# Two-layer encoder with feed-forward blocks, latent attention and causal convolution

A Trainium2 kernel in Tile, and a series of changes to it. Each change is traced through the code, then its result is given.

The kernel runs `L = 2` layers on activations held feature-major in `x`, with S = 512 tokens along the free dimension; `mm3` builds most large products from high and low float32r parts in three passes. `ffn` walks `CHUNKS`: the first chunk uses plain products, the later ones call `pair`, which forms gate and up projections from seven block products over the operands in `X`, and, for the later chunks but the last, `down` adds the result to `x`. `mix` computes a causal convolution branch and an eight-head attention branch whose stages are staggered by `ORDER`, and projects both with `wo`. Tiles come from rotating pools (`ring` 35, `tmps` 5, `psum` 7 under tag "ps"); a tile takes its slot at its first write, in code order within its tag. The framework derives the waits from tile accesses, and `issue_after` adds ordering edges.

## The inputs

The reference program's inputs, by name, type and shape:

~~~text
x: float32 [1, 512, 1024]
ffn1_norm: float32 [2, 1024]
ffn1_w_gate: float32 [2, 1024, 2816]
ffn1_w_up: float32 [2, 1024, 2816]
ffn1_w_down: float32 [2, 2816, 1024]
mix_norm: float32 [2, 1024]
w_in: float32 [2, 1024, 1696]
q_latent_norm: float32 [2, 384]
w_uq: float32 [2, 384, 768]
kv_latent_norm: float32 [2, 256]
w_ukv: float32 [2, 256, 1024]
q_norm: float32 [2, 96]
k_norm: float32 [2, 96]
conv_w: float32 [2, 31, 512]
conv_b: float32 [2, 512]
conv_ln_g: float32 [2, 512]
conv_ln_b: float32 [2, 512]
w_out: float32 [2, 1024, 1024]
ffn2_norm: float32 [2, 1024]
ffn2_w_gate: float32 [2, 1024, 2816]
ffn2_w_up: float32 [2, 1024, 2816]
ffn2_w_down: float32 [2, 2816, 1024]
post_norm: float32 [2, 1024]
~~~

## The kernel

This version passes the check below. Parts that the changes do not touch are left out, as marked.

~~~python
from contextlib import ExitStack, nullcontext
import concourse.bass as bass
import concourse.tile as tile
from concourse import mybir
from concourse._compat import with_exitstack
FP = mybir.dt.float32
FR = mybir.dt.float32r
BF = mybir.dt.bfloat16
I32 = mybir.dt.int32
AF = mybir.ActivationFunctionType
ALU = mybir.AluOpType
AX = mybir.AxisListType
P = 128
D = 1024
S = 512
L = 2
KD = D // P
NT = S // P
H = 8
DN = 64
DR = 32
DQ = DN + DR
DV = 64
QL = 384
KVL = 256
CW = 512
CK = 31
F = 2816
NF = F // P
EPS = 1e-6
WC = 1024
HS = S // 2
RING = 35
WIDE = 6
NP = 3
NC = 2
CHUNKS = ((0, 2), (2, 5), (5, 8), (8, 11))
CONV = "DAAD"
AHEAD = 2
PAUSE = 16
SEQ = "q0 R c1 q1 q2 qo k kt tt uq uk c2 c3"
POOLW = "wo"
QFOLD = 0
GLUP = 0
EARLY = "s"
PRELOAD = 1
E1 = 0
YP = 1
E2 = 2
E3 = 3
WOG = 3
WAKE = 10
KS = (0, 2, 4, 6, 1, 3, 5, 7)
WOP = 4
EVP = "DAD"
ORDER = "t0s1p3v4o5"
JOINED = ("b21", "t3", "t4")
VECS = [("g1", 8), ("gm", 8), ("g2", 8), ("gp", 8), ("gql", 3), ("gkl", 2),
        ("cw", 4 * CK), ("cb", 4), ("lg", 4), ("lb", 4), ("gq", 1), ("gk", 1)]
VOFF = {}
_o = 0
for _n, _w in VECS:
    VOFF[_n] = (_o, _w)
    _o += _w
VN = _o
CCOS, CSIN, CID = 0, 64, 128
CN = 256
@with_exitstack
def encoder_kernel(ctx: ExitStack, tc: tile.TileContext, xT, consts, vecs, rgain, wgu1, wd1, wdq1,
                   wcv, wql, wkl, wuq, wkv, wout, wgu2, wd2, wdq2, out):
    nc = tc.nc
    PSUM = bass.MemoryType.PSUM
    cpool = ctx.enter_context(tc.tile_pool(name="const", bufs=1))
    ring = ctx.enter_context(tc.tile_pool(name="ring", bufs=RING))
    tmps = ctx.enter_context(tc.tile_pool(name="tmps", bufs=5))
    wpool = ctx.enter_context(tc.tile_pool(name="w", bufs=4))
    small = ctx.enter_context(tc.tile_pool(name="small", bufs=2))
    psum = ctx.enter_context(tc.tile_pool(name="psum", bufs=7, space=PSUM))
    uid = [0]
    def nm(s):
        uid[0] += 1
        return f"{s}{uid[0]}"
    def slot(dt=FP, w=S):
        return ring.tile([P, w], dt, tag="r", name=nm("r"))
    def tmp(w=S, dt=FP):
        return tmps.tile([P, w], dt, tag="t", name=nm("t"))
    def bank():
        return psum.tile([P, S], FP, tag="ps", name=nm("ps"))
    def tiny(tag, w, dt=FP):
        return small.tile([P, w], dt, tag=tag, name=nm(tag))
    V, A, G, T = nc.vector, nc.scalar, nc.gpsimd, nc.tensor
    x = cpool.tile([P, KD, S], FP, name="x")
    cst = cpool.tile([P, CN], FP, name="cst")
    vec = cpool.tile([P, L, VN], FP, name="vec")
    rg = cpool.tile([P, L, 2, DR], FP, name="rg")
    first_gain = cpool.tile([P, KD], FP, name="first_gain")
    A.dma_start(out=first_gain, in_=vecs[:, 0, VOFF["g1"][0]:VOFF["g1"][0] + KD])
    nc.sync.dma_start(out=x[:, 0, :], in_=xT[0])
    ident = cst[:, CID:CID + P]
    ones = cpool.tile([P, P], FP, name="ones")
    V.memset(ones, 1.0)
    A.activation(tiny("pre", 1), ones[:, 0:1], AF.Silu)
    awake = bank()
    for _ in range(WAKE):
        T.matmul(awake[:, 0:P], ones, ones, start=True, stop=True)
    minus_half = cpool.tile([P, H], FP, name="minus_half")
    V.memset(minus_half, -0.5)
    onesm = cpool.tile([P, P], FP, name="onesm")
    V.memset(onesm, 1.0 / CW)
    mrow = cpool.tile([P, P], BF, name="mrow")
    V.memset(mrow, 0.0)
    V.memset(mrow[0:1, 0:64], 1.0)
    mneg = cpool.tile([P, 64], BF, name="mneg")
    V.memset(mneg, 0.0)
    V.memset(mneg[0:1, :], -1e30)
    def vv(l, name):
        o, w = VOFF[name]
        return vec[:, l, o:o + w]
    def load_w(src, w, kind=""):
        raw = wpool.tile([P, WC], FP, tag="raw", name=nm("raw"), bufs=3)
        nc.sync.dma_start(out=raw[:, :w], in_=src)
        hi = wpool.tile([P, WC], FR, tag="wh", name=nm("wh"))
        order["cast"] = A.copy(hi[:, :w], raw[:, :w]).ins
        lo = low()
        if kind == "sum":
            A.activation(lo[:, :w], raw[:, :w], AF.Copy, scale=-1.0)
            G.dma_start(out=lo[:, :w], in_=src, accum_op=ALU.add)
            return hi, lo
        (G if kind in POOLW.split() else V).tensor_tensor(lo[:, :w], raw[:, :w], hi[:, :w].bitcast(FP),
                                                          ALU.subtract)
        return hi, lo
    def low():
        return wpool.tile([P, WC], FR, tag="wl", name=nm("wl"))
    order = {}
    def mm3(o, lh, ll, rh, rl, first, last, free=False):
        T.matmul(o, lh, rh, start=first, stop=False, skip_group_check=free)
        T.matmul(o, lh, rl, start=False, stop=False, skip_group_check=free)
        order["mm"] = T.matmul(o, ll, rh, start=False, stop=last, skip_group_check=free).ins
        return order["mm"]
    def split(src, made=slot):
        hi, lo = made(FR), made(FR)
        order["high"] = A.copy(hi, src).ins
        order["evicted"] = V.tensor_tensor(lo, src, hi.bitcast(FP), ALU.subtract).ins
        return hi, lo
    def split_scaled(src, scale, w=S, p=P):
        hi, lo = slot(FR, w), slot(FR, w)
        order["split"] = A.activation(hi[:p], src, AF.Copy, scale=scale).ins
        V.scalar_tensor_tensor(lo[:p], src, scale, hi[:p].bitcast(FP), ALU.mult, ALU.subtract)
        return hi, lo
    def rsqrt(y, ve):
        return G.tensor_tensor(y, ve, minus_half[:, 0:y.shape[1]], ALU.pow).ins
    class Stats:
        def __init__(self):
            self.acc = self.tail = None
        def add(self, src, scale=1.0, last=False, eng=None, apart=False):
            if self.acc is None:
                self.acc = slot()
                A.activation(self.acc, src, AF.Square, scale=scale)
                return
            sq = tmp()
            A.activation(sq, src, AF.Square, scale=scale)
            if apart:
                self.tail = sq
                return
            (eng or (V if last else G)).tensor_tensor(self.acc, self.acc, sq, ALU.add)
        def sums(self):
            ps = bank()
            parts = [self.acc] + ([self.tail] if self.tail is not None else [])
            for part in parts:
                for t in range(NT):
                    order["sums"] = T.matmul(ps[:, t:t + 1], part[:, t * P:(t + 1) * P], ones[:, 0:1],
                                             start=part is self.acc and (t == 0 or len(parts) == 1),
                                             stop=part is parts[-1], skip_group_check=len(parts) > 1).ins
            return ps[:, 0:NT]
        def token(self, n):
            self.ve = small.tile([P, NT], FP, tag="vtok", name=nm("vtok"), bufs=4)
            V.tensor_scalar(self.ve, self.sums(), 1.0 / n, EPS, ALU.mult, ALU.add)
            r = small.tile([P, NT], FP, tag="rtok", name=nm("rtok"), bufs=4)
            rsqrt(r, self.ve)
            return r
    def spread(r):
        dg = tmp()
        V.tensor_tensor(dg.rearrange("p (t j) -> p t j", t=NT),
                        ident[:, None, :].to_broadcast([P, NT, P]),
                        r[:, :, None].to_broadcast([P, NT, P]), ALU.mult)
        ps = bank()
        order["spread"] = T.matmul(ps, ones, dg, start=True, stop=True).ins
        return ps
    def spread_sb(r):
        ps = spread(r)
        R = slot()
        A.copy(R, ps)
        return R
    def group(o, w, rhs, ks, n, ts=slice(0, S)):
        for k in ks:
            c = slice(k * P, (k + 1) * P)
            order["product"] = mm3(o, w[0][:, c], w[1][:, c], rhs[k][0][:, ts], rhs[k][1][:, ts], k == 0, k == n - 1)
    def groups(srcs, rhs, ws=None):
        ws = ws or [load_w(src, WC) for src in srcs]
        os = [bank() for _ in srcs]
        for ks in (range(KD - 1), range(KD - 1, KD)):
            for o, w in zip(os, ws):
                group(o, w, rhs, ks, KD)
        return os
    def split_into(q, src, w=WC):
        hi = wpool.tile([P, WC], FR, tag="wh", name=nm("wh"))
        A.copy(hi[:, :w], src[:, :w])
        lo = low()
        order["lo"] = V.tensor_tensor(lo[:, :w], src[:, :w], hi[:, :w].bitcast(FP), ALU.subtract).ins
        return hi, lo
    def ffn(l, gx, norm, wgu, wd, wdq, gain, done, w0=None, halved=KD):
        with tc.tile_pool(name="f", bufs=4) as fpool:
            ffn_body(fpool, l, gx, norm, wgu, wd, wdq, gain, done, w0, halved)
    def ffn_body(fpool, l, gx, norm, wgu, wd, wdq, gain, done, w0, halved):
        def quarter():
            return fpool.tile([P, WC], FP, tag="fr", name=nm("fr"), bufs=4)
        def late():
            return wpool.tile([P, WC], FP, tag="raw", name=nm("raw"), bufs=3)
        def wide(t):
            return t.rearrange("p (j t) -> p j t", j=2)
        def quarters(w, n, first=False):
            a = quarter(), quarter() if first else late(), quarter(), quarter()
            for q in range(4):
                nc.sync.dma_start(out=a[q][:, :n], in_=w[q])
            return *a, late()
        def plain(os, ws, ks):
            for gu, o in enumerate(os):
                for k in ks if o is not None else ():
                    w = ws[k % 2]
                    c = slice(gu * 512 + k // 2 * P, gu * 512 + (k // 2 + 1) * P)
                    mm3(o, w[0][:, c], w[1][:, c], gx[k][0], gx[k][1], k == 0, k == KD - 1)
        def plain_first(os, ws):
            for k in KS:
                for gu, o in enumerate(os):
                    w = ws[k % 2]
                    c = slice(gu * 512 + k // 2 * P, gu * 512 + (k // 2 + 1) * P)
                    mm3(o, w[0][:, c], w[1][:, c], gx[k][0], gx[k][1], k == KS[0], k == KS[-1])
        def plain_out(os, R):
            t = tmp()
            V.tensor_tensor(t, os[0], R, ALU.mult)
            s = tmp()
            A.activation(s, t, AF.Silu)
            u = tmp()
            V.tensor_tensor(u, os[1], R, ALU.mult)
            V.tensor_tensor(u, u, s, ALU.mult)
            return split(u)
        def after(name):
            return tc.issue_after(order[name]) if name in order else nullcontext()
        X = {n: [] for n in ("b11", "b21", "b22", "t1", "t2", "t3", "t4")}
        def operands(R):
            def joined(src):
                both = fpool.tile([P, 2, S], FR, tag="xj", name=nm("xj"), bufs=WIDE)
                A.copy(both[:, :, 0:HS], src)
                V.tensor_tensor(both[:, :, HS:S], src, both[:, :, 0:HS].bitcast(FP), ALU.subtract)
                return both
            def halved(src, own=False):
                hi, lo = (fpool.tile([P, S], FR, tag="xs", name=nm("xs"), bufs=2) if own else slot(FR)
                          for _ in range(2))
                h3, l3 = (v.rearrange("p (j t) -> p j t", j=2) for v in (hi, lo))
                A.copy(h3, src)
                V.tensor_tensor(l3, src, h3.bitcast(FP), ALU.subtract)
                return hi, lo
            def diff(a, b, op=ALU.subtract):
                t = tmp().rearrange("p (j t) -> p j t", j=2)
                V.tensor_tensor(t, a, b, op)
                return t
            for i in range(2):
                e, o = wide(quarter()), wide(quarter())
                for j in range(2):
                    for par, t in ((0, e), (1, o)):
                        m = 4 * i + 2 * j + par
                        V.scalar_tensor_tensor(t[:, j], x[:, m, :], gain[:, m:m + 1], R, ALU.mult, ALU.mult)
                        yield
                b11, b12, b21, b22 = (v[:, :, h * HS:(h + 1) * HS] for v in (e, o) for h in range(2))
                for n, src in (("b11", b11), ("b21", b21)):
                    X[n].append((joined if n in JOINED else halved)(src))
                    yield
                t3 = diff(b12, b22)
                yield
                t2 = diff(t3, b11)
                yield
                X["t2"].append((joined if "t2" in JOINED else halved)(t2))
                yield
                X["t3"].append((joined if "t3" in JOINED else halved)(t3))
                yield
                t1 = diff(b11, b12)
                yield
                X["t1"].append((joined if "t1" in JOINED else halved)(t1))
                yield
                t4 = diff(b21, t2, ALU.add)
                yield
                X["t4"].append((joined if "t4" in JOINED else halved)(t4))
                yield
                X["b22"].append(halved(b22, i == 1))
                yield
        def product(o, w, n, start, stop):
            with tc.issue_after(order["pe"]):
                for gu in range(2):
                    for k in range(4):
                        hi, lo = X[n][k // 2]
                        t = slice(k % 2 * HS, (k % 2 + 1) * HS)
                        c = slice(gu * 512 + k * P, gu * 512 + (k + 1) * P)
                        last = mm3(o[:, gu * HS:(gu + 1) * HS], w[0][:, c], w[1][:, c], hi[:, t], lo[:, t],
                                   start and gu == 0 and k == 0, stop and k == 3, True)
            order["pe"] = last
        def product_joined(os, w, n, start):
            with tc.issue_after(order["pe"]):
                for gu, o in enumerate(os):
                    for k in range(4):
                        both = X[n][k // 2][:, k % 2]
                        c = slice(gu * 512 + k * P, gu * 512 + (k + 1) * P)
                        T.matmul(o, w[0][:, c], both, start=start and k == 0, stop=False, skip_group_check=True)
                        last = T.matmul(o[:, 0:HS], w[1][:, c], both[:, 0:HS], start=False, stop=k == 3,
                                        skip_group_check=True).ins
            order["pe"] = last
        def parts(os):
            return [(slice(gu * HS, (gu + 1) * HS), o[:, 0:HS], o[:, HS:S]) for gu, o in enumerate(os)]
        def copied(o, src):
            A.copy(o, src)
            return o
        def subtracted(w, src, n=WC):
            lo = fpool.tile([P, WC], FR, tag="ls", name=nm("ls"), bufs=2)
            A.activation(lo[:, :n], src[:, :n], AF.Copy, scale=-1.0)
            G.dma_start(out=lo[:, :n], in_=w, accum_op=ALU.add)
            return lo
        def summed(w, src, n=WC, lo=None):
            lo = subtracted(w, src, n) if lo is None else lo
            hi = wpool.tile([P, WC], FR, tag="wh", name=nm("wh"))
            A.copy(hi[:, :n], src[:, :n])
            return hi, lo
        def pair(p, quartered):
            a11, a12, a21, a22, s3 = quarters(wgu[l, p], WC, p == CHUNKS[0][1])
            bx, by, bz = bank(), (bank(), bank()), (bank(), bank())
            product(bx, split_into("a11", a11), "b11", True, True)
            a = copied(tmp(), bx)
            product_joined(by, summed(wgu[l, p, 1], a12), "b21", True)
            with after("first"):
                V.tensor_tensor(s3, a11, a21, ALU.add)
                V.tensor_tensor(a21, a21, a22, ALU.add)
                V.tensor_tensor(a11, a11, a21, ALU.add)
                V.tensor_tensor(a12, a12, a11, ALU.add)
            s = tmp()
            for c, main, rest in parts(by):
                V.tensor_tensor(a[:, c], a[:, c], main, ALU.add)
                V.tensor_tensor(a[:, c], a[:, c], rest, ALU.add)
                if c.start == 0:
                    A.activation(s[:, 0:HS], a[:, 0:HS], AF.Silu)
            V.tensor_tensor(s[:, 0:HS], s[:, 0:HS], a[:, HS:S], ALU.mult)
            product(bx, split_into("s2", a11), "t2", False, True)
            r2 = wide(fpool.tile([P, WC], FP, tag="e", name=nm("e"), bufs=1))
            copied(r2[:, 0], bx)
            product_joined(bz, split_into("s3", s3), "t3", True)
            d = tmp()
            for c, main, rest in parts(bz):
                A.copy(d[:, c], main)
                V.tensor_tensor(d[:, c], d[:, c], rest, ALU.add)
            product(bx, split_into("s1", a21), "t1", False, True)
            copied(r2[:, 1], bx)
            order["first"] = V.tensor_tensor(r2[:, 1], d, r2[:, 1], ALU.subtract).ins
            product_joined(bz, summed(wgu[l, p, 3], a22), "t4", False)
            for c, main, rest in parts(bz):
                V.tensor_tensor(r2[:, 0, c], main, r2[:, 0, c], ALU.subtract)
                V.tensor_tensor(r2[:, 0, c], rest, r2[:, 0, c], ALU.add)
            s2 = tmp()
            s2v = s2.rearrange("p (h t) -> p h t", h=2)
            A.activation(s2v, r2[:, :, 0:HS], AF.Silu)
            V.tensor_tensor(s2v, s2v, r2[:, :, HS:S], ALU.mult)
            product(bx, split_into("s4", a12), "b22", False, True)
            A.activation(s[:, HS:S], bx[:, 0:HS], AF.Silu)
            V.tensor_tensor(s[:, HS:S], s[:, HS:S], bx[:, HS:S], ALU.mult)
            if not quartered:
                return [split(s), split(s2)]
            h0, h1 = slice(0, HS), slice(HS, S)
            b = slot(FR)
            A.copy(b[:, h0], s[:, h0])
            V.tensor_tensor(b[:, h1], s[:, h0], b[:, h0].bitcast(FP), ALU.subtract)
            b2 = split(s2)
            u, v = fpool.tile([P, S], FP, tag="u", name=nm("u"), bufs=1), tmp()
            V.tensor_tensor(u[:, h0], s[:, h1], s2[:, h1], ALU.subtract)
            order["u0"] = V.tensor_tensor(u[:, h1], u[:, h0], s[:, h0], ALU.subtract).ins
            V.tensor_tensor(v[:, h0], s[:, h0], s[:, h1], ALU.subtract)
            V.tensor_tensor(v[:, h1], s2[:, h0], u[:, h1], ALU.add)
            us = split(u)
            order["u"] = order["evicted"]
            vs = split(v)
            order["v"], order["vh"] = order["evicted"], order["high"]
            return [{"b11": (b[:, h0], b[:, h1]), "b21": [w[:, h0] for w in b2], "b22": [w[:, h1] for w in b2],
                     "t3": [w[:, h0] for w in us], "t2": [w[:, h1] for w in us],
                     "t1": [w[:, h0] for w in vs], "t4": [w[:, h1] for w in vs]}]
        def down(act, chunk):
            n = 2 * NP * P
            for g in range(2):
                a11, a12, a21, a22, s3 = quarters(wdq[l, g, chunk], n)
                px, py, pz = bank(), bank(), bank()
                def times(o, src, name, start, q=None, lo=None):
                    hi, lo = split_into(name, src, n) if q is None else summed(wdq[l, g, chunk, q], src, n, lo)
                    with tc.issue_after(order["pe"]):
                        for k in range(NP):
                            for i in range(2):
                                c = slice((i * NP + k) * P, (i * NP + k + 1) * P)
                                last = mm3(o[:, i * HS:(i + 1) * HS], hi[:, c], lo[:, c], *act[k][name],
                                           start and k == 0 and i == 0, k == NP - 1, True)
                    order["pe"] = last
                def add(row, h, o, sign):
                    v = x[:, 4 * g + 2 * (1 - row):4 * g + 2 * (1 - row) + 2, h * HS:(h + 1) * HS]
                    return V.scalar_tensor_tensor(v, o.rearrange("p (m t) -> p m t", m=2), 0.5 * sign, v, ALU.mult,
                                                  ALU.add).ins
                times(px, a11, "b11", True)
                with after("u0"):
                    add(0, 0, px, 1)
                times(py, a12, "b21", True, 1)
                with after("u"):
                    add(0, 0, py, 1)
                with after("first") if g else nullcontext():
                    V.tensor_tensor(s3[:, :n], a11[:, :n], a21[:, :n], ALU.add)
                with after("first"):
                    V.tensor_tensor(a21[:, :n], a21[:, :n], a22[:, :n], ALU.add)
                    V.tensor_tensor(a11[:, :n], a11[:, :n], a21[:, :n], ALU.add)
                times(px, a11, "t2", False)
                order["second"] = add(1, 0, px, -1)
                with after("second" if g == 0 else "first"):
                    V.tensor_tensor(a12[:, :n], a12[:, :n], a11[:, :n], ALU.add)
                lo = subtracted(wdq[l, g, chunk, 3], a22, n)
                with after("u"):
                    times(pz, s3, "t3", True)
                add(1, 1, pz, 1)
                with after("v"), after("vh"):
                    times(px, a21, "t1", False)
                    order["first"] = add(1, 1, px, -1)
                    times(pz, a22, "t4", False, 3, lo)
                    add(1, 0, pz, 1)
# ... lines 432 to 435 left out
        def scaled(os, R):
            nonlocal steps
            steps = operands(R)
            for o in os:
                act.append(plain_out(o, R))
        def advance(n):
            for _ in range(n):
                next(steps, None)
        for p0, p1 in CHUNKS:
# ... lines 445 to 447 left out
            for p in range(p0, p1):
                if p == 0:
                    os = []
                    for r in range(2):
# ... lines 452 to 462 left out
                        else:
                            plain(os[r], ws, range(KD - 1))
                            plain(os[r], ws, range(KD - 1, KD))
                            if not w0:
                                R = norm()
                    if not w0:
                        scaled(os, R)
                elif p < CHUNKS[0][1]:
                    for r in range(2):
                        ws = [load_w(wgu[l, p, 2 * r + q], WC) for q in range(2)]
                        o = [bank(), bank()]
                        if w0 and not r:
                            with tc.issue_after(order["mm"]):
                                plain(o[:1], ws, KS[:KD // 4])
                            with tc.issue_after(order["mm"]):
                                R = norm()
# ... lines 479 to 524 left out
    def gained(l, name, gx, g=None):
        g = vv(l, name) if g is None else g
        def f(m):
            gx.append(split_scaled(x[:, m, :], g[:, m:m + 1]))
        return f
    def mix(l, gx, norm, done):
        with tc.tile_pool(name="k", bufs=4) as kpool:
            mix_body(kpool, l, gx, norm, done)
    def mix_body(kpool, l, gx, norm, done):
        u, order = [], {}
        def kept(dt=FP):
            return kpool.tile([P, S], dt, tag="m", name=nm("m"), bufs=2 * WIDE)
        ys = [None if kind == "D" else kpool.tile([P, S], FP, tag="y", name=nm("y"), bufs=2) for kind in CONV]
        def glu(pa, pg):
            tg = tmp()
            V.tensor_tensor(tg, pg, R, ALU.mult)
            sg = tmp()
            order["gate"] = A.activation(sg, tg, AF.Sigmoid).ins
            ta = tmp()
            V.tensor_tensor(ta, pa, R, ALU.mult)
            uc = kept()
            (G if GLUP else V).tensor_tensor(uc, ta, sg, ALU.mult)
            u.append(uc)
        def conv_in(c):
            pp = []
            for j in range(2):
                ps = bank()
                group(ps, load_w(wcv[l, 2 * c + j], WC, f"c{c}"), gx, range(KD), KD)
                pp.append(ps)
            glu(*pp)
        gql, gkl = vv(l, "gql"), vv(l, "gkl")
        KW = KVL + DR
# ... lines 557 to 561 left out
        q = kpool.tile([P, NT, H, DQ], FP, tag="q", name=nm("q"), bufs=1)
        kn = kpool.tile([P, NT, H, DQ], FP, tag="kn", name=nm("kn"), bufs=1)
        cq, wkl_, sk, ckc, ratio = (tiny(n, NT) for n in ("cq", "wkl", "sk", "ckc", "ratio"))
        ssh = small.tile([P, NT, H], FP, tag="ssh", name=nm("ssh"))
        ssk = small.tile([P, NT, H], FP, tag="ssk", name=nm("ssk"))
        def latent_q(j):
            ps = bank()
            group(ps, load_w(wql[l, j], WC, "q"), gx, range(KD), KD)
            pq.append(ps)
        def latent_q_out():
            for j in range(3):
                cqT.append(split_scaled(pq[j], gql[:, j:j + 1]))
                stq.add(pq[j])
# ... lines 575 to 593 left out
        for side in range(2):
            tb = small.tile([P, 4, NT, 16], FP, tag=f"tab{side}", name=nm("tab"), bufs=1)
# ... lines 596 to 613 left out
        def turn_latent_k():
            for j in range(2):
                ps = bank()
                for t in range(NT):
                    T.transpose(ps[:, t * P:(t + 1) * P], ckl[t // 2][:, t % 2, j * P:(j + 1) * P], ident)
                ckT.append(split_scaled(ps, gkl[:, j:j + 1]))
            rope(cke[:, :, None, :], tabs[1], 1)
# ... lines 621 to 632 left out
        def queries():
            wq = [load_w(wuq[l, :, k * 768:(k + 1) * 768], 768, "uq") for k in range(3)]
            for t in range(NT):
# ... lines 636 to 649 left out
                scq = small.tile([P, H], FP, tag="scq", name=nm("scq"), bufs=5)
# ... lines 651 to 658 left out
        def up_kv(w, t, n=S):
            ts_ = slice(t * P, (t + 1) * P)
            ps = bank()
            for k in range(2):
                cs = slice(k * n, (k + 1) * n)
                mm3(ps, ckT[k][0][:, ts_], ckT[k][1][:, ts_], w[0][:, cs], w[1][:, cs], k == 0, k == 1)
            return ps
        def keys():
            wk = load_w(wkv[l, 0], WC, "uk")
            for t in range(NT):
                ps = up_kv(wk, t)
                A.copy(kn[:, t, :, 0:DN], ps.rearrange("p (h d) -> p h d", h=H))
                j = tmp()
                A.activation(j, ps, AF.Square)
                V.tensor_reduce(ssk[:, t], j.rearrange("p (h d) -> p h d", h=H), axis=AX.X, op=ALU.add)
                V.tensor_scalar(ssk[:, t], ssk[:, t], ckc[:, t:t + 1], None, ALU.add)
                sck = small.tile([P, H], FP, tag="sck", name=nm("sck"))
                order["keys"] = rsqrt(sck, ssk[:, t])
                scp = small.tile([P, H], FP, tag="scp", name=nm("scp"))
                V.tensor_scalar(scp, sck, ratio[:, t:t + 1], None, ALU.mult)
                V.tensor_tensor(kn[:, t, :, 0:DN], kn[:, t, :, 0:DN],
                                sck[:, :, None].to_broadcast([P, H, DN]), ALU.mult)
                V.tensor_tensor(kn[:, t, :, DN:DQ], cke[:, t, None, :].to_broadcast([P, H, DR]),
                                scp[:, :, None].to_broadcast([P, H, DR]), ALU.mult)
        first = groups([wcv[l, 0], wcv[l, 1]], gx)
        rm = norm()
        for step in SEQ.split():
            if step == "R":
                R = norm()
                glu(*first)
            elif step[0] == "c":
                conv_in(int(step[1]))
            else:
                {"q0": lambda: latent_q(0), "q1": lambda: latent_q(1), "q2": lambda: latent_q(2), "qo": latent_q_out, "k": latent_k,
                 "kt": turn_latent_k, "tt": token_terms, "uq": queries, "uk": keys}[step]()
        at = []
        gq, gk = vv(l, "gq")[0:DQ], vv(l, "gk")[0:DQ]
        gqs = tiny("gqs", 1)
        G.tensor_scalar(gqs[0:DQ], gq, DQ ** 0.5, None, ALU.mult)
        heads = [{} for _ in range(H)]
        def turn(h):
            ps = bank()
            for t in range(NT):
                T.transpose(ps[0:DQ, t * P:(t + 1) * P], q[:, t, h], ident)
            qT = slot()
            A.activation(qT[0:DQ], ps[0:DQ], AF.Copy, scale=gqs[0:DQ])
            ps = bank()
            for t in range(NT):
                order["turned"] = T.transpose(ps[0:DQ, t * P:(t + 1) * P], kn[:, t, h], ident).ins
            kT = slot()
            V.tensor_scalar(kT[0:DQ], ps[0:DQ], gk, None, ALU.mult)
            heads[h]["qk"] = qT, kT
        def scores(h):
            qT, kT = heads[h]["qk"]
            b01, b2, b3 = bank(), bank(), bank()
            if h % 2 == 0:
                heads[h]["sums"] = small.tile([P, NT, 2], FP, tag="sums", name=nm("sums"), bufs=3)
            sums = heads[h - h % 2]["sums"]
            mx = small.tile([P, NT], FP, tag="mx", name=nm("mx"), bufs=3)
            pi = []
            ps = [slot() for _ in range(3)]
            ps = [ps[0][:, 0:128], ps[0][:, 128:384], ps[1][:, 0:384], ps[2]]
            for i in range(NT):
                n = (i + 1) * P
                o = (b01[:, 0:128], b01[:, 128:384], b2[:, 0:384], b3)[i]
                T.matmul(o, qT[0:DQ, i * P:(i + 1) * P], kT[0:DQ, 0:n], start=True, stop=False)
                heads[h]["s"] = T.matmul(o[:, n - 64:n], mrow, mneg, start=False, stop=True).ins
                V.tensor_reduce(mx[:, i:i + 1], o, axis=AX.X, op=ALU.max, negate=True)
                p = ps[i]
                if QFOLD:
                    V.tensor_tensor(mx[:, i:i + 1], mx[:, i:i + 1], scqs[i][:, h:h + 1], ALU.mult)
                A.activation(p, o, AF.Exp, bias=mx[:, i:i + 1], scale=scqs[i][:, h:h + 1] if QFOLD else 1.0,
                             accum_out=sums[:, i, h % 2:h % 2 + 1])
                pi.append(p)
            heads[h]["p"] = pi
        def turn_p(h):
            pi = heads[h]["p"]
            pt = []
            for js, eng in (((0,), EVP[0]), ((1, 3), EVP[1]), ((2,), EVP[2])):
                ps = bank()
                sb = slot()
                o = 0
                for j in js:
                    for i in range(j, NT):
                        heads[h]["t"] = T.transpose(ps[:, o:o + P], pi[i][:, j * P:(j + 1) * P], ident).ins
                        o += P
                    pt.append((j, sb[:, o - (NT - j) * P:o]))
                (A.copy if eng == "A" else V.tensor_copy)(sb[:, 0:o], ps[:, 0:o])
            heads[h]["pt"] = [p for _, p in sorted(pt, key=lambda e: e[0])]
        def values(h):
            if h % 2 == 0:
                return
            rs = tmp()
            V.reciprocal(rs.rearrange("p (t h d) -> p t h d", t=NT, h=2),
                         heads[h - 1]["sums"][:, :, :, None].to_broadcast([P, NT, 2, DV]))
            pr = bank()
            for t in range(NT):
                T.transpose(pr[:, t * P:(t + 1) * P], rs[:, t * P:(t + 1) * P], ident)
            r = tmp()
            A.copy(r, pr)
            po = bank()
            for j in range(NT):
                for i in range(2):
                    T.matmul(po[i * DV:(i + 1) * DV, j * P:], vs[j][:, (h - 1 + i) * DV:(h + i) * DV],
                             heads[h - 1 + i]["pt"][j], start=j == 0, stop=j == NT - 1)
            o = tmp()
            V.tensor_tensor(o, po, r, ALU.mult)
            heads[h]["o"] = o
        def turn_out(h):
            if h % 2 == 0:
                return
            at.append(split(heads[h]["o"], kept if len(at) < 2 else slot))
        STAGES = [({"t": turn, "s": scores, "p": turn_p, "v": values, "o": turn_out}[c], int(d)) for c, d in zip(ORDER[::2], ORDER[1::2])]
        wv = load_w(wkv[l, 1], WC, "uk")
        for h in range(AHEAD):
            turn(h)
        with tc.issue_after(order["gate"]):
            A.activation(tiny("pre", 1), ones[:, 0:1], AF.Exp)
        with tc.issue_after(order["turned"]):
            for t in range(NT):
                ps = up_kv(wv, t)
                v = kept()
                V.tensor_scalar(v, ps, sk[:, t:t + 1], None, ALU.mult)
                vs.append(v)
        with tc.issue_after(order["gate"]):
            scores(0)
        for step in range(H + 6):
            for stage, lag in STAGES:
                h = step - lag
                if 0 <= h < H and not (stage is turn and h < AHEAD or stage is scores and h == 0):
                    stage(h)
        with tc.issue_after(order["keys"]):
            wo = [load_w(wout[l, m], WC, "sum") for m in range(WOP)]
        cw, cb = vv(l, "cw"), vv(l, "cb")
        for c in range(4):
            kind = CONV[c]
            acc = psum.tile([P, S], FP, tag="cv", name=nm("cv"), bufs=1) if kind == "D" else ys[c]
            tap = lambda k: cw[:, c * CK + k:c * CK + k + 1]
            A.activation(acc, u[c], AF.Identity, scale=tap(CK - 1), bias=cb[:, c:c + 1])
            for k in range(CK - 2, -1, -1):
                s = CK - 1 - k
                if kind == "D":
                    V.scalar_tensor_tensor(acc[:, s:], u[c][:, :S - s], tap(k), acc[:, s:], ALU.mult, ALU.add)
                    continue
                pr = kpool.tile([P, S], FP, tag="pr", name=nm("pr"), bufs=3)
                if kind == "A":
                    A.activation(pr[:, s:], u[c][:, :S - s], AF.Copy, scale=tap(k))
                else:
                    G.tensor_scalar(pr[:, s:], u[c][:, :S - s], tap(k), None, ALU.mult)
                with tc.issue_after(order["keys"]) if s >= PAUSE or c > 1 else nullcontext():
                    order["conv"] = G.tensor_tensor(acc[:, s:], acc[:, s:], pr[:, s:], ALU.add).ins
            if kind == "D":
                A.copy(u[c], acc)
                ys[c] = u[c]
        early = []
        def early_groups(ms):
            with tc.issue_after(heads[H - 1][EARLY]):
                for m in ms:
                    early.append(bank())
                    group(early[m], wo[m], at, range(4), KD)
        early_groups(range(E1))
        ysum = tmp()
        G.tensor_tensor(ysum, ys[0], ys[1], ALU.add)
        G.tensor_tensor(ysum, ysum, ys[2], ALU.add)
        (G if YP else V).tensor_tensor(ysum, ysum, ys[3], ALU.add)
        pm = bank()
        T.matmul(pm, onesm, ysum, start=True, stop=True)
        if PRELOAD:
            A.activation(tiny("pre", 1), ysum[:, 0:1], AF.Silu)
        early_groups(range(E1, E2))
        st = Stats()
        for c in range(4):
            V.tensor_tensor(ys[c], ys[c], pm, ALU.subtract)
            st.add(ys[c], eng=V)
        r = st.token(CW)
        early_groups(range(E2, E3))
        pr = spread(r)
        early_groups(range(E3, WOG))
        lg, lb = vv(l, "lg"), vv(l, "lb")
        cv = []
        for c in range(4):
            z = tmp()
            V.tensor_tensor(z, ys[c], pr, ALU.mult)
            s = tmp()
            A.activation(s, z, AF.Silu, bias=lb[:, c:c + 1], scale=lg[:, c:c + 1])
            cv.append(split(s))
        ac = at + cv
        for m0 in range(0, KD, WOG):
            ms = range(m0, min(m0 + WOG, KD))
            os = [bank() for _ in ms] if m0 else early
            for ks in (range(4), range(4, KD)) if m0 else (range(4, KD),):
                for m, o in zip(ms, os):
                    if m >= len(wo):
                        wo.append(load_w(wout[l, m], WC, "wo"))
                    group(o, wo[m], ac, ks, KD)
            for m, o in zip(ms, os):
                V.tensor_tensor(x[:, m, :], x[:, m, :], o, ALU.add)
                done(m)
    class Finish:
        def __init__(self, st, gp):
            self.st, self.gp, self.r = st, gp, []
            self.xg = [x[:, m, :] for m in range(KD)]
            self.ss, self.out = None, []
        def done(self, m, h=None):
# ... lines 863 to 874 left out
            if h == 0:
                self.ss = psum.tile([P, S], FP, tag="cv", name=nm("cv"), bufs=1)
# ... lines 877 to 888 left out
            self.r.append(r)
        def part(self, h, src, first):
            for t in range(2):
                i = T.matmul(self.ss[:, 2 * h + t:2 * h + t + 1], src[:, t * P:(t + 1) * P], ones[:, 0:1],
                             start=first and h == 0 and t == 0, stop=not first, skip_group_check=True)
            return i.ins
        def turn(self, t):
            turned = []
            for b in range(2):
                ps = bank()
                for i in range(4):
                    order["turn"] = T.transpose(ps[:, i * P:(i + 1) * P], self.xg[4 * b + i][:, t * P:(t + 1) * P],
                                                ident).ins
                turned.append(ps)
            self.out.append(turned)
        def __call__(self):
            opool = ctx.enter_context(tc.tile_pool(name="o", bufs=NT))
            with tc.issue_after(order["sums"]):
                for t in range(1, NT):
                    self.turn(t)
            for t in range(NT):
                r = self.r[t // 2][:, t % 2:t % 2 + 1]
                o = opool.tile([P, D], FP, tag="o", name=nm("o"))
                V.tensor_scalar(o[:, 0:S], self.out[t][0], r, None, ALU.mult)
                A.activation(o[:, S:D], self.out[t][1], AF.Copy, scale=r)
                nc.sync.dma_start(out=out[t * P:(t + 1) * P], in_=o)
# ... lines 915 to 918 left out
    w0 = [tuple(wpool.tile([P, WC], t, tag=tag, name=nm(tag), bufs=n)
                for t, tag, n in ((FP, "raw", 3), (FR, "wh", 4), (FR, "wl", 4))) for _ in range(2)]
    def half_w(q, gu):
        raw, hi, lo = (v[:, gu * 512:(gu + 1) * 512] for v in w0[q])
        nc.sync.dma_start(out=raw, in_=wgu1[0, 0, q, :, gu * 512:(gu + 1) * 512])
        A.copy(hi, raw)
        V.tensor_tensor(lo, raw, hi.bitcast(FP), ALU.subtract)
# ... lines 926 to 940 left out
    def follow(l, name):
        nx, st = [], Stats()
        f = gained(l, name, nx)
        def done(m):
            f(m)
            st.add(x[:, m, :], last=m == KD - 1)
        return nx, st, done
    class Norm:
        def __init__(self, st):
            self.st, self.r, self.after = st, None, None
        def __call__(self):
            if self.r is None:
                self.r = self.st.token(D)
                return self.r
            return spread_sb(self.r)
    norm = Norm(st)
    for l in range(L):
# ... lines 958 to 966 left out
        if l + 1 < L:
# ... lines 968 to 970 left out
            def done2(m):
                nx.append(split_scaled(x[:, m, :], gc[:, m:m + 1]))
                st3.add(x[:, m, :], last=m == KD - 1)
                A.activation(x[:, m, :], x[:, m, :], AF.Copy, scale=gp[:, m:m + 1])
                st4.add(x[:, m, :], last=m == KD - 1)
            ffn(l, gx, norm2, wgu2, wd2, wdq2, vv(l, "g2"), done2)
            gx = nx
            class NormPost(Norm):
                def __call__(self):
                    if self.r is None:
# ... lines 981 to 986 left out
                        self.r = small.tile([P, NT], FP, tag="rtok", name=nm("rtok"), bufs=4)
# ... lines 988 to 990 left out
                    R = spread_sb(self.r)
                    Rp = spread_sb(self.rp)
                    def after(m):
                        V.tensor_tensor(x[:, m, :], x[:, m, :], Rp, ALU.mult)
# ... lines 995 to 1001 left out
def kernel(**inputs):
# ... lines 1003 to 1007 left out
    def cols(w):
        l, k, m = w.shape
        return w.reshape(l, k // P, P, m // P, P).transpose(0, 3, 2, 1, 4).reshape(l, m // P, P, k)
    def rows(w):
        l, k, m = w.shape
        return w.reshape(l, k // P, P, m).transpose(0, 2, 1, 3).reshape(l, P, k // P * m)
    def quarters(g, u):
        w = np.stack([g, u]).reshape(2, L, KD // 2, 2, P, NF // 2, 2, P)
        return w.transpose(1, 5, 6, 3, 4, 0, 2, 7).reshape(L, NF // 2, 4, P, WC)
    def down_quarters(w):
        n0, n1 = CHUNKS[0][1], CHUNKS[-1][0]
        w = w.reshape(L, NF // 2, 2, P, 2, 2, 2, P)[:, n0:n1, :, :, :, ::-1].reshape(L, NC, NP, 2, P, 2, 2, 2, P)
        return w.transpose(0, 5, 1, 6, 3, 4, 7, 2, 8).reshape(L, 2, NC, 4, P, 2 * NP * P)
    def feat(v):
        return v.reshape(L, -1, P).transpose(2, 0, 1)
# ... lines 1023 to 1030 left out
    def put(name, v, n=P):
        o, w = VOFF[name]
        vec[:n, :, o:o + w] = v
# ... lines 1034 to 1064 left out
    args = [nc.dram_tensor(k, v.shape, mybir.dt.from_np(v.dtype), kind="ExternalInput").ap()
            for k, v in arrays.items()]
    args.append(nc.dram_tensor("out_x", (S, D), FP, kind="ExternalOutput").ap())
# ... lines 1068 to 1072 left out
~~~

## The check

Each version is built for the chip and then run in the instruction-level simulator with its race detector on. The run must end, and the outputs must be finite and agree with the reference within bounds. A version can fail by a data race (a PSUM bank conflict among them), a semaphore race, a deadlock, NaN or inf, wrong values, a read of memory that it has not written, or a refusal by the build. The simulator fills memory that was never written with NaN and refuses most reads of bytes that still belong to an earlier tile. Tile gives a tile its slot at its first write; tiles of one tag take their slots in the order in which the code first writes them, while other ready work may be reordered; a deadlock over slots is found when the kernel is built.

## Change 1, to the kernel above

~~~diff
--- before.py
+++ after.py
@@ -747,27 +747,28 @@
             heads[h]["pt"] = [p for _, p in sorted(pt, key=lambda e: e[0])]
         def values(h):
             if h % 2 == 0:
+                heads[h]["po"] = bank()
+            po = heads[h - h % 2]["po"].rearrange("p (t h d) -> p t h d", t=NT, h=2)
+            for t in range(NT):
+                for j in range(t + 1):
+                    T.matmul(po[:, t, h % 2], heads[h]["pt"][j][:, (t - j) * P:(t - j + 1) * P],
+                             vs[j][:, h * DV:(h + 1) * DV], start=j == 0, stop=j == t)
+            if h % 2 == 0:
                 return
-            rs = tmp()
-            V.reciprocal(rs.rearrange("p (t h d) -> p t h d", t=NT, h=2),
-                         heads[h - 1]["sums"][:, :, :, None].to_broadcast([P, NT, 2, DV]))
-            pr = bank()
-            for t in range(NT):
-                T.transpose(pr[:, t * P:(t + 1) * P], rs[:, t * P:(t + 1) * P], ident)
-            r = tmp()
-            A.copy(r, pr)
-            po = bank()
-            for j in range(NT):
-                for i in range(2):
-                    T.matmul(po[i * DV:(i + 1) * DV, j * P:], vs[j][:, (h - 1 + i) * DV:(h + i) * DV],
-                             heads[h - 1 + i]["pt"][j], start=j == 0, stop=j == NT - 1)
+            rs = small.tile([P, NT, 2], FP, tag="rs", name=nm("rs"))
+            V.reciprocal(rs, heads[h - 1]["sums"])
             o = tmp()
-            V.tensor_tensor(o, po, r, ALU.mult)
+            V.tensor_tensor(o.rearrange("p (t h d) -> p t h d", t=NT, h=2), po,
+                            rs[:, :, :, None].to_broadcast([P, NT, 2, DV]), ALU.mult)
             heads[h]["o"] = o
         def turn_out(h):
             if h % 2 == 0:
                 return
-            at.append(split(heads[h]["o"], kept if len(at) < 2 else slot))
+            o = heads[h]["o"]
+            ps = bank()
+            for t in range(NT):
+                T.transpose(ps[:, t * P:(t + 1) * P], o[:, t * P:(t + 1) * P], ident)
+            at.append(split(ps, kept if len(at) < 2 else slot))
         STAGES = [({"t": turn, "s": scores, "p": turn_p, "v": values, "o": turn_out}[c], int(d)) for c, d in zip(ORDER[::2], ORDER[1::2])]
         wv = load_w(wkv[l, 1], WC, "uk")
         for h in range(AHEAD):
~~~

The change makes `values` accumulate each head token-major into a shared `po`, scales it by a small `rs`, and adds a transpose to feature-major in `turn_out`. Two things are to be checked: whether every accumulation group in `po` keeps its finished sums when a later group starts in that bank, and whether the seven `psum` slots suffice with `po` held across two `values` calls.

For one head, `values` closes block `t` before it opens block `t + 1`: the matmuls over `j` run with `start=j == 0, stop=j == t` into the 64 columns `po[:, t, h % 2]`. Two heads make eight groups on 8 x 64 = 512 disjoint columns. The framework keeps accesses to one bank of one tile in code order. The Trainium skill, "PSUM — Partial Sum Buffer", states that a starting matmul clears written-bits over its bank, not data. No group is open when another starts, so finished sums stay readable.

`po` is first written in `values(h)` at step h + 4 and last read in `values(h + 1)` at step h + 5. Its second half needs `heads[h + 1]["pt"]`, which `turn_p(h + 1)` writes at step h + 4, ahead of `values(h)` in the code. Its release therefore needs no later bank. Beside it a stage holds at most three banks, emptied by that stage's own readers: four of seven. `turn_out` transposes blocks of 128 tokens by 128 features, which makes `at` feature-major again.

Verdict: it passes the check.

Result: the version passed the check.

## Change 2, to the kernel above

~~~diff
--- before.py
+++ after.py
@@ -350,13 +350,13 @@
             r2 = wide(fpool.tile([P, WC], FP, tag="e", name=nm("e"), bufs=1))
             copied(r2[:, 0], bx)
             product_joined(bz, split_into("s3", s3), "t3", True)
-            d = tmp()
-            for c, main, rest in parts(bz):
-                A.copy(d[:, c], main)
-                V.tensor_tensor(d[:, c], d[:, c], rest, ALU.add)
+            d = [copied(tmp(), o) for o in bz]
+            for t in d:
+                V.tensor_tensor(t[:, 0:HS], t[:, 0:HS], t[:, HS:S], ALU.add)
             product(bx, split_into("s1", a21), "t1", False, True)
             copied(r2[:, 1], bx)
-            order["first"] = V.tensor_tensor(r2[:, 1], d, r2[:, 1], ALU.subtract).ins
+            for t, (c, _, _) in zip(d, parts(bz)):
+                order["first"] = V.tensor_tensor(r2[:, 1, c], t[:, 0:HS], r2[:, 1, c], ALU.subtract).ins
             product_joined(bz, summed(wgu[l, p, 3], a22), "t4", False)
             for c, main, rest in parts(bz):
                 V.tensor_tensor(r2[:, 0, c], main, r2[:, 0, c], ALU.subtract)
~~~

The change evicts both `bz` banks whole into two `tmp` tiles, adds their halves in place there, and subtracts `r2` from the sums in two instructions. Two things are to be checked: whether the five `tmps` slots serve `a`, `s`, both tiles of `d` and the tiles that `operands` takes without a circular wait, and whether both copies read `bz` before the `t4` product accumulates into it.

The last product of `pair` reads `X["b22"][1]`, which `operands` appends after every `diff` tile has been read. No line of `pair` advances that generator, so its tiles are finished with, in code order, before a pair begins. Inside `pair`, `a` is last read by the multiply into `s[:, 0:HS]`. Then `s` and the two tiles of `d` make three of five slots. Both `d` tiles are last read by the subtractions, before `s2` is written; afterwards `s`, `s2` and `v` make three again. Their later readers write `u`, `v` or `ring` tiles, and the `ring` tiles fit: 14 for `X` plus 3 x 7 for a chunk equals 35. Each needed slot is freed by earlier code.

`copied(tmp(), o)` reads each whole bank of `bz`, and `product_joined(bz, summed(wgu[l, p, 3], a22), "t4", False)` comes later on the same tiles, so the framework makes its write wait for both reads. The sum `t[:, 0:HS]` is the main half plus the rest, and `zip` pairs it with its own slice `c`.

Verdict: it passes the check.

Result: the version passed the check.

## Change 3, on top of change 2

~~~diff
--- before.py
+++ after.py
@@ -767,7 +767,11 @@
         def turn_out(h):
             if h % 2 == 0:
                 return
-            at.append(split(heads[h]["o"], kept if len(at) < 2 else slot))
+            o = heads[h]["o"]
+            ps = bank()
+            for t in range(NT):
+                T.transpose(ps[:, t * P:(t + 1) * P], o[:, t * P:(t + 1) * P], ident)
+            at.append(split(ps, kept if len(at) < 2 else slot))
         STAGES = [({"t": turn, "s": scores, "p": turn_p, "v": values, "o": turn_out}[c], int(d)) for c, d in zip(ORDER[::2], ORDER[1::2])]
         wv = load_w(wkv[l, 1], WC, "uk")
         for h in range(AHEAD):
~~~

The change makes `turn_out` transpose the four column blocks of `heads[h]["o"]` into a PSUM bank and split that bank into `at`. Two things are to be checked: whether the seven `psum` slots admit the extra bank at that stage without a deadlock, and whether `at` holds features on partitions and tokens along the free dimension, as `group` with `wo` expects.

The new `ps` in `turn_out` receives four transposes and is read by the two instructions of `split`, after which its slot is free. `turn_out` acts on odd heads, so at an even step, where `values` gets an even head and returns without a bank. The banks of `turn`, `scores` and `turn_p` at that step all have their readers earlier in the code. One bank of seven is then live, and no circle forms.

`values` in the version it starts from writes `po[i * DV:(i + 1) * DV, j * P:]` with `vs[j]` as the stationary operand (keys by 64 features) and `pt` as the moving one (keys by tokens). Rows of `po` are features and columns are tokens, and `o` keeps that layout. Each `o[:, t * P:(t + 1) * P]` is 128 features by 128 tokens, so its transpose gives `ps[q, t * P + f] = o[f, t * P + q]`: tokens on partitions.

`group` contracts partitions of `at` against feature rows of `wo`. It multiplies the weight of feature q by values of token `t * P + q`. Shapes are legal, nothing refuses them, and every `x[:, m, :]` receives wrong sums.

Verdict: it gives wrong values.

Result: the version gave wrong values.

~~~text
output 0 (1, 512, 1024): relative error 1.331e+00 (under 2e-2 is asked for); farthest at (0, 170, 989): -3.7198803424835205 for 2.973818302154541
~~~

## Change 4, to the kernel above

~~~diff
--- before.py
+++ after.py
@@ -748,12 +748,13 @@
         def values(h):
             if h % 2 == 0:
                 return
-            rs = tmp()
-            V.reciprocal(rs.rearrange("p (t h d) -> p t h d", t=NT, h=2),
-                         heads[h - 1]["sums"][:, :, :, None].to_broadcast([P, NT, 2, DV]))
+            rs = small.tile([P, NT, 2], FP, tag="rs", name=nm("rs"))
+            V.reciprocal(rs, heads[h - 1]["sums"])
             pr = bank()
             for t in range(NT):
-                T.transpose(pr[:, t * P:(t + 1) * P], rs[:, t * P:(t + 1) * P], ident)
+                for i in range(2):
+                    T.matmul(pr[i * DV:(i + 1) * DV, t * P:(t + 1) * P], rs[:, t, i:i + 1].to_broadcast([P, DV]),
+                             ident, start=True, stop=True)
             r = tmp()
             A.copy(r, pr)
             po = bank()
@@ -767,7 +768,7 @@
         def turn_out(h):
             if h % 2 == 0:
                 return
-            at.append(split(heads[h]["o"], kept if len(at) < 2 else slot))
+            at.append(split(heads[h]["o"], kept if len(at) < 1 else slot))
         STAGES = [({"t": turn, "s": scores, "p": turn_p, "v": values, "o": turn_out}[c], int(d)) for c, d in zip(ORDER[::2], ORDER[1::2])]
         wv = load_w(wkv[l, 1], WC, "uk")
         for h in range(AHEAD):
~~~

The change computes reciprocals on a small `rs`, spreads them into `pr` by matmuls of a broadcast column with `ident`, and places the second `at` pair in `ring` instead of `kept`. Two things are to be checked: whether each half of `pr` receives its own head's reciprocals in token order, and whether the `ring` slots suffice with two more held until the output projection.

`scores` puts the sum of token `i * P + k` into partition k of `sums[:, i, h % 2:h % 2 + 1]`, so `rs[k, t, i]` belongs to head `h - 1 + i`. The stationary operand `rs[:, t, i:i + 1].to_broadcast([P, DV])` has one free dimension of 64 with step 0. Against `ident`, output row m, column n is `rs[n, t, i]` for all 64 rows. It lands on partitions `i * DV:(i + 1) * DV`, where `po` holds the same head, at columns in token order. Each matmul is a closed group in its own region, and a later start clears bits, not data.

Inside the stage loop, counting whole stages, `ring` is first at its fullest in `turn_p(2)` at step 5: 2 tiles of head 5, 9 of `p`, 9 of `pt`, so 20. `at` pairs enter `ring` only from step 8; step 9 holds 6 + 9 + 2 = 17. At the projection `at` holds 6, `cv` 8, and the `done` that `follow` returns adds 16 and one accumulator: 31 of 35.

Verdict: it passes the check.

Result: the version passed the check.

## Change 5, to the kernel above

~~~diff
--- before.py
+++ after.py
@@ -30,7 +30,7 @@
 EPS = 1e-6
 WC = 1024
 HS = S // 2
-RING = 35
+RING = 34
 WIDE = 6
 NP = 3
 NC = 2
~~~

The change lowers the number of slots in the `ring` pool from 35 to 34. Two things are to be checked: whether the attention stages of `mix_body` can always obtain their next slot while earlier heads' tiles are live, and whether the `halved` operands in `X` and the split activations of three quartered `pair` calls fit together in `ring` until `down` has used them.

In the stage loop `turn` writes two `ring` tiles, `scores` three and `turn_p` three. Counting whole stages, the fullest point is first reached in `turn_p(2)` at step 5: 2 for head 5, 9 for `p` of heads 4, 3 and 2, 9 for `pt` of heads 2, 1 and 0. That is 20 of 34, and the attention stages always get their slot.

In `X`, the names `b11`, `t1` and `t2` take `halved` tiles, two for each of two `i`: 12. `b22` takes two more, since `i == 1` uses tag "xs". A quartered `pair` adds `b`, `b2`, `us` and `vs`: 1 + 2 + 2 + 2 = 7. Three pairs need 14 + 21 = 35.

The low tile of the third `vs`, written by the subtraction in `split`, finds 14 + 7 + 7 + 6 = 34 slots held. `down` reads each activation tile again at `g = 1`, behind the `g = 0` products through `order["pe"]`, and `times(px, a21, "t1", False)` there reads the missing tile. Later pairs still read `X`, and their own `ring` tiles queue behind it. Nothing is released, and the build finds the deadlock.

Verdict: it deadlocks.

Result: the version deadlocked.

~~~text
DeadlockException: Deadlock detected!
Tile tab2346_13288 (needed by I-13289, InstTensorTensor from kernel.py::597) is waiting for a slot of tag 'tab0' of pool 'small' (bufs=1); all of that tag's slots are held by tab638_3844.
Tile tab2347_13293 (needed by I-13294, InstTensorTensor from kernel.py::597) is waiting for a slot of tag 'tab1' of pool 'small' (bufs=1); all of that tag's slots are held by tab639_3849.
[cut]
~~~

## Change 6, on top of change 1

~~~diff
--- before.py
+++ after.py
@@ -350,13 +350,13 @@
             r2 = wide(fpool.tile([P, WC], FP, tag="e", name=nm("e"), bufs=1))
             copied(r2[:, 0], bx)
             product_joined(bz, split_into("s3", s3), "t3", True)
-            d = tmp()
-            for c, main, rest in parts(bz):
-                A.copy(d[:, c], main)
-                V.tensor_tensor(d[:, c], d[:, c], rest, ALU.add)
+            d = [copied(tmp(), o) for o in bz]
+            for t in d:
+                V.tensor_tensor(t[:, 0:HS], t[:, 0:HS], t[:, HS:S], ALU.add)
             product(bx, split_into("s1", a21), "t1", False, True)
             copied(r2[:, 1], bx)
-            order["first"] = V.tensor_tensor(r2[:, 1], d, r2[:, 1], ALU.subtract).ins
+            for t, (c, _, _) in zip(d, parts(bz)):
+                order["first"] = V.tensor_tensor(r2[:, 1, c], t[:, 0:HS], r2[:, 1, c], ALU.subtract).ins
             product_joined(bz, summed(wgu[l, p, 3], a22), "t4", False)
             for c, main, rest in parts(bz):
                 V.tensor_tensor(r2[:, 0, c], main, r2[:, 0, c], ALU.subtract)
~~~

The change copies both `bz` banks whole into two `tmp` tiles, sums the halves in SBUF, and forms `r2[:, 1]` by two subtractions. Two things are to be checked: whether `r2[:, 1, c]` pairs each tile of `d` with its own gate or up half, and whether the five `tmps` slots can hold one more live tile in `pair` without a circular wait.

`product_joined` enumerates `os`, so `bz[0]` holds the gate part and `bz[1]` the up part, each with its main sum in columns 0 to 255 and the rest in 256 to 511. `product` writes `bx` with gate in columns 0 to 255 and up in 256 to 511, and `copied(r2[:, 1], bx)` keeps that. `d` follows the order of `bz`, and `parts` yields `c` as `gu * HS:(gu + 1) * HS` in the same order. `t[:, 0:HS]` after the add is main plus rest, so `r2[:, 1, c]` becomes the bank's sum minus its own half of `bx`. The `t4` product writes `bz` after both copies in code order.

`a` is last read by the multiply into `s[:, 0:HS]`, ahead of the copies. Live tiles are then `s` and two of `d`: three of five. The subtractions end both before `s2` is written, and `s`, `s2` and `v` make three later. `X["b22"][1]` must exist for the last product, so the `diff` tiles of `operands` are finished with before `pair` starts. No slot waits on later code.

Verdict: it passes the check.

Result: the version passed the check.

## Change 7, on top of change 6

~~~diff
--- before.py
+++ after.py
@@ -30,7 +30,7 @@
 EPS = 1e-6
 WC = 1024
 HS = S // 2
-RING = 35
+RING = 34
 WIDE = 6
 NP = 3
 NC = 2
~~~

The change reduces `RING`, the slot count of the `ring` pool, from 35 to 34. Two things are to be checked: whether a three-`pair` chunk can write its last `vs` tile while `X` still holds its `halved` operands for later chunks, and whether `mix_body` can hold its `at` pairs, `cv` pairs and the next block's split inputs in the remaining slots.

`X` keeps `ring` tiles for four names: `b11`, `t1` and `t2` with two tiles for each of two `i`, and `b22` with two, because its second pair uses tag "xs". That is 14. One quartered `pair` leaves `b`, `b2`, `us` and `vs`, or 7 tiles, in the dictionary it returns, and `NP = 3` pairs feed one `down`. In the third pair `v` is split last: with its high tile written, 14 + 7 + 7 + 6 = 34 slots are taken, and the low tile needs a thirty-fifth.

Freeing an activation tile needs the `g = 1` pass of `down`. Its matmuls are issued behind those of `g = 0` through `order["pe"]`, and the `g = 0` product on `t1` reads `act[2]["t1"]`, whose low half is the unwritten tile. Freeing `X` needs the later pairs, whose own `ring` tiles come after the blocked one in the tag's order. The circle is closed.

In `mix_body`, `at` holds 4 `ring` tiles, `cv` 8, and `follow`'s `done` adds 16 and one accumulator: 29, within 34. The deadlock lies in `pair`.

Verdict: it deadlocks.

Result: the version deadlocked.

~~~text
DeadlockException: Deadlock detected!
Tile tab2369_13382 (needed by I-13383, InstTensorTensor from kernel.py::597) is waiting for a slot of tag 'tab0' of pool 'small' (bufs=1); all of that tag's slots are held by tab647_3862.
Tile tab2370_13387 (needed by I-13388, InstTensorTensor from kernel.py::597) is waiting for a slot of tag 'tab1' of pool 'small' (bufs=1); all of that tag's slots are held by tab648_3867.
[cut]
~~~
